# A change to a kernel

A Trainium2 kernel in Tile for eight cores. Each change is traced through the code before it is run; then its result is given, and at the end why.

## The inputs

From the reference program:

~~~python
D_MODEL = 1024
BATCH = 1
SEQ = 256
DEPTH = 1
GRID_W = 64
CTX_LEN = 256
MIX_WIDTH = D_MODEL // 2
HEAD_DIM = 64
GQA_HEADS = MIX_WIDTH // HEAD_DIM
GQA_KV_HEADS = GQA_HEADS // 4
NA_HEADS = MIX_WIDTH // HEAD_DIM
NA_WIN_ROWS = 8
NA_WIN_COLS = 16
FOURIER_WIDTH = MIX_WIDTH
FOURIER_GROUPS = 4
FOURIER_GROUP_DIM = FOURIER_WIDTH // FOURIER_GROUPS
CONV_WIDTH = MIX_WIDTH
CONV_KERNEL = 31
N_BRANCHES = 4
N_EXPERTS = 16
N_EXPERT_GROUPS = 4
EXPERTS_PER_GROUP = N_EXPERTS // N_EXPERT_GROUPS
TOP_K = 2
EXPERT_FF = D_MODEL // 2
Q_BLOCK = 128
ROPE_THETA = 10000.0
EPS = 1e-6
ATTN_SCALE = HEAD_DIM ** -0.5
GQA_Q_WIDTH = GQA_HEADS * HEAD_DIM
GQA_KV_WIDTH = GQA_KV_HEADS * HEAD_DIM
NA_WIDTH = NA_HEADS * HEAD_DIM
PROJ_SIZES = (GQA_Q_WIDTH, GQA_KV_WIDTH, GQA_KV_WIDTH, NA_WIDTH, NA_WIDTH, NA_WIDTH,
              FOURIER_WIDTH, 2 * CONV_WIDTH, N_BRANCHES * D_MODEL)
PROJ_SPLITS = tuple(int(v) for v in np.cumsum(PROJ_SIZES)[:-1])
def setup_float32(seed: int = 0) -> dict:
    key = jax.random.key(0)
    ks = jax.random.split(key, 22)
    D = D_MODEL
    def nrm(k, shape, std):
        return jax.random.normal(k, shape, jnp.float32) * std
    return {
        "x": nrm(ks[0], (BATCH, SEQ, D), 1.0),
        "c": nrm(ks[1], (BATCH, D), 1.0),
        "ctx": nrm(ks[2], (BATCH, CTX_LEN, D), 1.0),
        "c_ctx": nrm(ks[3], (D,), 1.0),
        "w_mod": nrm(ks[4], (DEPTH, D, 6 * D), 0.5 * D ** -0.5),
        "b_mod": nrm(ks[5], (DEPTH, 6 * D), 0.02),
        "norm1_g": 1.0 + nrm(ks[6], (DEPTH, D), 0.02),
        "norm2_g": 1.0 + nrm(ks[7], (DEPTH, D), 0.02),
        "w_in": nrm(ks[8], (DEPTH, D, IN_WIDTH), D ** -0.5),
        "q_norm_g": 1.0 + nrm(ks[9], (DEPTH, HEAD_DIM), 0.02),
        "k_norm_g": 1.0 + nrm(ks[10], (DEPTH, HEAD_DIM), 0.02),
        "na_rpb": nrm(ks[11], (DEPTH, NA_HEADS, 2 * NA_WIN_ROWS - 1, 2 * NA_WIN_COLS - 1), 0.02),
        "conv_w": nrm(ks[12], (DEPTH, CONV_KERNEL, CONV_WIDTH), CONV_KERNEL ** -0.5),
        "conv_b": nrm(ks[13], (DEPTH, CONV_WIDTH), 0.01),
        "conv_norm_g": 1.0 + nrm(ks[14], (DEPTH, CONV_WIDTH), 0.02),
        "w_branch": nrm(ks[15], (DEPTH, N_BRANCHES, MIX_WIDTH, D), MIX_WIDTH ** -0.5),
        "w_out": nrm(ks[16], (DEPTH, D, D), D ** -0.5),
        "w_router": nrm(ks[17], (D, N_EXPERTS), D ** -0.5),
        "router_bias": nrm(ks[18], (N_EXPERTS,), 0.01),
        "w_expert_gu": nrm(ks[19], (DEPTH, N_EXPERTS, D, 2 * EXPERT_FF), D ** -0.5),
        "w_expert_down": nrm(ks[20], (DEPTH, N_EXPERTS, EXPERT_FF, D), EXPERT_FF ** -0.5),
        "final_norm_g": 1.0 + nrm(ks[21], (D,), 0.02),
    }
def setup_float32(seed=0):
    import zlib
    import numpy as np
    out = dict(_drawn_inputs(seed))
    spreads = {}
    factors = {'norm1_g': 5.516,
     'q_norm_g': 5.938,
     'k_norm_g': 8.0,
     'na_rpb': 64.0,
     'conv_b': 28.343,
     'conv_norm_g': 38.879,
     'final_norm_g': 7.511,
     'norm2_g': 7.797,
     'router_bias': 3.606}
    for name, (base, spread) in spreads.items():
        noise = np.random.default_rng([zlib.crc32(name.encode()), seed]).standard_normal(out[name].shape)
        drawn = base * np.exp(spread * noise) if base else spread * noise
        out[name] = __import__('jax').numpy.asarray(drawn.astype(out[name].dtype))
    for name, factor in factors.items():
        out[name] = (out[name] * factor).astype(out[name].dtype)
    return out
def setup_inputs():
    return {k: jnp.asarray(v).astype(jnp.bfloat16) for k, v in setup_float32(0).items()}
~~~

## The kernel

This version passes the check below. Parts that the changes do not touch are left out, as marked.

~~~python
import numpy as np
import ml_dtypes
from concourse import mybir
import concourse.bass as bass
BF = mybir.dt.bfloat16
F32 = mybir.dt.float32
A = mybir.AluOpType
F = mybir.ActivationFunctionType
X = mybir.AxisListType.X
G8 = [list(range(8))]
W8 = ("core_a", "core_b", "hbm")
EPS = 1e-6
NEG = -1e30
def input_shard_spec():
    return {
        "x": (None, W8, None),
        "ctx": (None, W8, None),
        "c": (None, W8),
        "c_ctx": (W8,),
        "w_mod": (None, W8, None),
        "na_rpb": (None, W8, None, None),
        "conv_w": (None, None, W8),
        "conv_b": (None, W8),
        "conv_norm_g": (None, W8),
        "w_branch": (None, None, None, W8),
        "w_expert_gu": (None, W8, None, None),
        "w_expert_down": (None, W8, None, None),
    }
def _consts():
    bf = ml_dtypes.bfloat16
    c = {}
    i64 = np.eye(64)
    dup = np.block([[i64, i64], [i64, i64]])
    rev = np.zeros((128, 128))
    for a in range(2):
        for q in range(64):
            rev[a * 64 + q, a * 64 + 63 - q] = 1.0
    c["cb"] = np.concatenate([np.eye(128), rev, dup, np.ones((128, 128))], 1).astype(bf)
    t = np.arange(256)
    inv = 10000.0 ** (-np.arange(16, dtype=np.float64) / 16)
    ang = np.concatenate([(t // 64)[:, None] * inv, (t % 64)[:, None] * inv], -1)
    cos, sin = np.cos(ang), np.sin(ang)
    cd = np.repeat(cos, 2, axis=1)
    sd = np.stack([-sin, sin], -1).reshape(256, 64)
    rope = np.stack([cd, sd], 1).reshape(2, 128, 2, 64).transpose(1, 0, 2, 3).reshape(128, 256).astype(np.float32)
    th = 2 * np.pi * ((t[:, None] * t[None, :]) % 256) / 256
    cs = np.concatenate([np.cos(th)[:, 0:129], np.sin(th)[:, 0:129]], 1)
    c["dftl"] = cs.reshape(2, 128, 258).transpose(1, 0, 2).reshape(128, 516).astype(np.float32)
    d = np.arange(128)
    td = 2 * np.pi * ((d[:, None] * d[None, :]) % 128) / 128
    sc = 1.0 / np.sqrt(256 * 128)
    hv = []
    for h in range(2):
        cc = np.cos(td)[:, h * 64:h * 64 + 64] * sc
        ss = -np.sin(td)[:, h * 64:h * 64 + 64] * sc
        hv.append(np.concatenate([cc, cc, ss, ss], 1))
    c["dftd"] = np.concatenate(hv, 0).astype(np.float32)
    m = np.full((64, 64), NEG)
    for q in range(64):
        s = min(max(q - 8, 0), 48)
        m[63 - q, s:s + 16] = 0.0
    c["fcs"] = np.concatenate([rope, np.concatenate([m, m], 0)], 1).astype(np.float32)
    return c
def kernel(tc, ins, outs):
    nc = tc.nc
    V, S, P, T, SP = nc.vector, nc.scalar, nc.gpsimd, nc.tensor, nc.sync
    K = {k: nc.inline_tensor(v, name="k_" + k) for k, v in _consts().items()}
    pid = nc.sync.partition_id()
    ET = mybir.EngineType
    with tc.sbuf_pool(name="sb", bufs=1) as sb, tc.psum_pool(name="ps", bufs=8) as pp, \
            tc.manual_schedule(engines={ET.PE, ET.SP, ET.Pool, ET.DVE, ET.Activation}):
        n_ = [0]
        TAGS = {}
        for grp in (["wgu0", "OR"], ["YY", "wgu1"], ["wm2", "wd1"], ["wq", "wd0"], ["hr1", "wo0"], ["HT00", "msd"],
                    ["xn", "gt"], ["dftl", "act"], ["junk", "f1s"], ["Pb00", "u"], ["Pb01", "uhl"],
                    ["Pb10", "x1"], ["Pb11", "h2"], ["QK0", "xo"], ["QK1", "x2"], ["QK2", "gd"], ["QK3", "gb"],
                    ["PT0", "ob"], ["hf0", "zt"], ["hf1", "zth"], ["zs", "zy"], ["hs00", "h2b"], ["hs01", "h2l"],
                    ["GC", "zb0"], ["dftd", "xT"], ["GS", "yfn"], ["QB0", "gz0"], ["QB1", "gz1"], ["QB2", "gz2"], ["QB3", "gz3"]):
            for g in grp:
                TAGS[g] = "T_" + grp[0]
        def st(shape, dt=F32, name=None):
            n_[0] += 1
            name = name or f"t{n_[0]}"
            if name in TAGS:
                return sb.tile(shape, dt, name=name, tag=TAGS[name])
            return sb.tile(shape, dt, name=name)
        def pt(shape, dt=F32):
            n_[0] += 1
            return pp.tile(shape, dt, name=f"p{n_[0]}", tag="ps")
        def bc(ap, pos, shape):
            return ap.unsqueeze(pos).to_broadcast(shape)
        def after(dst, src):
            P.tensor_copy(dst, src)
        cf = st([128, 2], BF, "cf")
        SP.dma_start(out=cf[:, 0:1], in_=ins["c"].rearrange("o p -> p o"))
        P.dma_start(out=cf[:, 1:2], in_=ins["c_ctx"][:].unsqueeze(1))
        wm1 = st([128, 2048], BF, "wm1")
        SP.dma_start(out=wm1[:], in_=ins["w_mod"][0, :, 0:2048])
        xs = st([64, 1024], BF, "xs")
        S.dma_start(out=xs[0:32, :], in_=ins["x"][0])
        S.dma_start(out=xs[32:64, :], in_=ins["ctx"][0])
        cb = st([128, 512], BF, "cb")
        identb, revb, dupb, onesb = (cb[:, i * 128:(i + 1) * 128] for i in range(4))
        va = st([64, 128], BF, "va")
        SP.dma_start(out=va[0:48, :], in_=ins["b_mod"][0].rearrange("(r f) -> r f", f=128))
        for i, nm in enumerate(["norm1_g", "norm2_g"]):
            SP.dma_start(out=va[48 + 8 * i:56 + 8 * i, :], in_=ins[nm][0].rearrange("(r f) -> r f", f=128))
        SP.dma_start(out=cb[:, 0:128], in_=K["cb"][:, 0:128])
        win = ins["w_in"][0].rearrange("(k p) f -> p k f", p=128)
        wq = st([128, 8, 6, 64], BF, "wq")
        wab = st([128, 8, 256], BF, "wab")
        SP.dma_start(out=wq[:, :, 0, :], in_=win[:, :, bass.ds(pid * 64, 64)])
        for i in range(2):
            SP.dma_start(out=wq[:, :, 2 + 2 * i, :], in_=win[:, :, bass.ds((pid // 4) * 64 + (512 + 128 * i), 64)])
        for i in range(3):
            SP.dma_start(out=wq[:, :, 1 + 2 * i, :], in_=win[:, :, bass.ds(pid * 64 + (768 + 512 * i), 64)])
        fcs = st([128, 320], F32, "fcs")
        gqk = st([128, 2, 64], BF, "gqk")
# ... lines 119 to 123 left out
        V.memset(epst[:], EPS)
        dmy = st([128, 4], F32, "dmy")
        S.activation(dmy[:, 0:1], epst[:], F.Tanh)
        onesf = st([128, 128], F32, "onesf")
        V.memset(onesf[:], 1.0)
# ... lines 129 to 131 left out
        V.memset(jk[:], 0.0)
        def warm(n, dst=None):
            jp = pt([128, 512])
            for _ in range(n):
                T.matmul(jp[:], jk[:, 0:128], jk[:], start=True, stop=True)
        warm(6)
        Zh = st([128, 288], BF, "Zh")
        Zl = st([128, 288], BF, "Zl")
        V.memset(Zh[:], 0.0)
        V.memset(Zl[:], 0.0)
        mr = st([128, 8, 32], F32, "mr")
        hr = [[st([128, 8, 8, 32], BF, f"hr0{l}") for l in range(2)]]
        hr1 = st([128, 2, 8, 8, 32], BF, "hr1")
        hr.append([hr1[:, 0], hr1[:, 1]])
        zqr = st([128, 8, 2], F32, "zqr")
        mr2 = st([128, 8, 32], F32, "mr2")
        YY = st([128, 4, 8, 256], BF, "YY")
        ur = st([128, 8, 32], F32, "ur")
        HM = st([128, 2, 8, 4, 32], BF, "HM")
        GR = st([128, 8, 64], BF, "GR")
        mrv = st([128, 2048], BF, "mrv")
        outs1 = [mr[:], hr[0][0][:], hr[0][1][:], hr1[:], zqr[:], mr2[:], YY[:], ur[:], HM[:], GR[:], mrv[:]]
        with tc.collective(replica_groups=G8, shared_outs=outs1, sems=19) as cc:
            sem = list(cc.sems)
            def allgather(dst, src, i):
                cc.remote_dma_broadcast_einops(dst, src, remote_sem=sem[i], repeat="R p f -> S p R f")
            def alltoall(dst, src, i):
                cc.remote_dma_broadcast_einops(dst, src, remote_sem=sem[i], rearrange="R p S f -> S p R f")
            cth = st([128, 2])
            S.activation(cth[:], cf[:], F.Tanh, scale=0.5)
            csil = st([128, 2])
            c4 = st([128, 2, 2], BF)
            V.scalar_tensor_tensor(out=c4[:, 0, :], in0=cth[:], scalar=1.0, in1=cf[:], op0=A.add, op1=A.mult)
            V.scalar_tensor_tensor(out=csil[:], in0=cth[:], scalar=1.0, in1=cf[:], op0=A.add, op1=A.mult)
            V.tensor_tensor(out=c4[:, 1, :], in0=csil[:], in1=c4[:, 0, :], op=A.subtract)
            c4f = c4[:].rearrange("p l s -> p (l s)")
            mp = pt([128, 16, 2, 2])
            for i in range(16):
                T.matmul(mp[:, i].rearrange("p l s -> p (l s)"), wm1[:, i * 128:(i + 1) * 128], c4f, start=True, stop=True)
            vps = pt([128, 64], BF)
            T.transpose(vps[:], va[:], identb[0:64, 0:64])
            warm(3)
            xn = st([64, 1024], F32, "xn")
            junk = st([64, 1024], BF, "junk")
# ... lines 176 to 178 left out
            m1 = st([128, 16, 2], F32, "m1")
            V.tensor_reduce(m1[:], mp[:].rearrange("p t l s -> p t s l"), axis=X, op=A.add)
            allgather(mr[:], m1[:].rearrange("p t s -> p (t s)"), 0)
            ms = st([64, 1])
            V.tensor_tensor(out=ms[:], in0=ssq[:, 0:1], in1=ssq[:, 1:2], op=A.add)
            V.tensor_scalar(ms[:], ms[:], 1.0 / 1024, EPS, op0=A.mult, op1=A.add)
            rs = st([64, 1])
            P.tensor_tensor(out=rs[:], in0=ms[:], in1=mhalf[0:64, 0:1], op=A.pow)
            identf = st([128, 128], F32, "identf")
            V.tensor_copy(identf[:], identb)
            vc = st([128, 64], F32, "vc")
            V.tensor_copy(vc[:], vps[:])
            bp1 = st([128, 48], F32, "bp1")
            V.tensor_copy(bp1[:], vc[:, 0:48])
            for k in (1, 4):
                V.tensor_scalar(bp1[:, 8 * k:8 * k + 8], vc[:, 8 * k:8 * k + 8], 1.0, None, op0=A.add)
            V.tensor_scalar(xn[:, 0:576], xs[:, 0:576], rs[:], None, op0=A.mult)
            S.mul(xn[:, 576:1024], xs[:, 576:1024], rs[:])
            xnp = pt([128, 8, 2, 32])
            for k in range(8):
                T.transpose(xnp[:, k].rearrange("p s j -> p (s j)"), xn[:, k * 128:(k + 1) * 128], identf[0:64, 0:64])
            warm(8)
            cc.wait_inc(sem[0], 16, acquire=[mr[:]])
            mred = st([128, 16, 2], F32, "mred")
            V.tensor_reduce(mred[:].rearrange("p t s -> p (t s)"), mr[:].rearrange("p r f -> p f r"), axis=X, op=A.add)
            Am = st([128, 8, 2])
            V.scalar_tensor_tensor(out=Am[:], in0=mred[:, 8:16, :], scalar=0.5, in1=bc(bp1[:, 8:16], 2, [128, 8, 2]), op0=A.mult, op1=A.add)
            V.tensor_tensor(out=Am[:], in0=Am[:], in1=bc(vc[:, 48:56], 2, [128, 8, 2]), op=A.mult)
            Bm = st([128, 8, 2])
            V.scalar_tensor_tensor(out=Bm[:], in0=mred[:, 0:8, :], scalar=0.5, in1=bc(bp1[:, 0:8], 2, [128, 8, 2]), op0=A.mult, op1=A.add)
            for s in range(2):
                hf = st([128, 8, 32], F32, f"hf{s}")
# ... lines 211 to 219 left out
            HT = [[st([128, 16, 4, 32], BF, f"HT{s}{t}") for t in range(2)] for s in range(2)]
            def fill(s, l):
                for t in range(2):
                    V.tensor_copy(HT[s][t][:, 8 * l:8 * l + 8], hr[s][l][:, 4 * t:4 * t + 4].rearrange("p r k j -> p k r j"))
            def lhs(s, t, l, k):
                return HT[s][t][:, l * 8 + k].rearrange("p r j -> p (r j)")
            def proj(dst, w, s, t, ls):
                for l in ls:
                    for k in range(8):
                        T.matmul(dst, lhs(s, t, l, k), w(k), start=(l == 0 and k == 0), stop=(l == 1 and k == 7))
            cc.wait_inc(sem[1], 16, acquire=[hr[0][0][:]])
            fill(0, 0)
            Px = [pt([128, 384]) for _ in range(2)]
# ... lines 233 to 236 left out
            proj(Px[1][:], wqx, 0, 1, [0])
            cc.wait_inc(sem[2], 16, acquire=[hr[0][1][:]])
            SP.dma_start(out=fcs[:], in_=K["fcs"][:])
            SP.dma_start(out=gqk[:, 0, :], in_=ins["q_norm_g"][0].partition_broadcast(128))
# ... lines 241 to 261 left out
            GC = st([128, 2, 2, 64], F32, "GC")
            GS = st([128, 2, 2, 64], F32, "GS")
# ... lines 264 to 268 left out
            proj(Px[1][:], wqx, 0, 1, [1])
            cc.wait_inc(sem[3], 16, acquire=[hr[1][0][:]])
            fill(1, 0)
            cc.wait_inc(sem[4], 16, acquire=[hr[1][1][:]])
            fill(1, 1)
            wm2 = st([128, 4096], BF, "wm2")
# ... lines 275 to 286 left out
            VV = st([128, 4, 2, 132], BF, "VV")
            V.memset(VV[:, :, :, 64:65], 1.0)
            QK = [st([128, 4, 64], F32, f"QK{t}") for t in range(4)]
            QB = [st([128, 2, 5, 64], BF, f"QB{t}") for t in range(4)]
# ... lines 291 to 293 left out
            def take_v(t, vsrc):
                S.copy(VV[:, t, :, 0:64], vsrc)
                V.tensor_tensor(out=VV[:, t, :, 66:130], in0=vsrc, in1=VV[:, t, :, 0:64], op=A.subtract)
            def split(t):
                i0 = 0 if t < 2 else 1
                src = QK[t][:].rearrange("p (i h) c -> p h i c", h=2)[:, :, i0:2]
                hi = QB[t][:, :, 0:4:2][:, :, i0:2]
                lo = QB[t][:, :, 1::3][:, :, i0:2]
                V.tensor_copy(hi, src)
                V.tensor_tensor(out=lo, in0=src, in1=hi, op=A.subtract)
                S.copy(QB[t][:, :, 3], QB[t][:, :, 2])
            def qk_transposes(t):
                ts = slice(t * 128, t * 128 + 128)
                for h in range(2):
                    if t < 2:
                        T.transpose(qtp[:, h, ts], QB[t][:, h, 0:2].rearrange("p a c -> p (a c)"), identb)
                    T.transpose(khp[:, h, ts], QB[t][:, h, 2:4].rearrange("p a c -> p (a c)"), identb)
                    T.transpose(klp[:, h, ts], QB[t][:, h, 4], identb)
# ... lines 312 to 360 left out
            def proj_a(t):
                pa = pt([128, 256])
                proj(pa[:], wqa, 0, t, [0, 1])
                return pa
            def glu(pa):
                th = st([128, 64])
                S.activation(th[:], pa[:, 64:128], F.Tanh, scale=0.5)
                z = st([128, 2, 64])
                V.scalar_tensor_tensor(out=z[:], in0=bc(th[:], 1, [128, 2, 64]), scalar=1.0, in1=bc(pa[:, 0:64], 1, [128, 2, 64]), op0=A.add, op1=A.mult)
                S.copy(fu[:, len(z2)], pa[:, 128:256])
                z2.append(z)
# ... lines 372 to 397 left out
            def scores(hd, t):
# ... lines 399 to 409 left out
                return sp_
            def softmax(hd, t, sp_):
                nm = st([128, 1])
                V.reduce_max(nm[:], sp_[:], axis=X, negate=True)
                Pb[hd, t] = st([128, 512], BF, f"Pb{hd}{t}")
                S.activation(Pb[hd, t][:], sp_[:], F.Exp, bias=nm[:])
# ... lines 416 to 440 left out
            def load_wo(h, c):
                SP.dma_start(out=wo[h][:, c:c + 2], in_=ins["w_out"][0].rearrange("(k p) d -> p k d", p=128)[:, 4 * h + c:4 * h + c + 2])
# ... lines 443 to 450 left out
            gps = {}
            def gate(n, l):
                if l == 0 and n % 2 == 0:
                    gps[n // 2] = pt([128, 2, 256])
                gp = gps[n // 2]
                for k in range(8):
                    T.matmul(gp[:, n % 2].rearrange("p (r j) -> p r j", r=8), wg[:, k, n], hr[0][l][:, :, k, :], start=(l == 0 and k == 0), stop=(l == 1 and k == 7))
                if l == 1 and n % 2 == 1:
                    S.activation(gt[:, n - 1:n + 1], gp[:], F.Tanh, scale=0.5)
            zps = {}
            def zmul(n):
                zps[n] = pt([128, 256])
                for r in range(8):
                    T.matmul(zps[n][:], wb[:, n, r], YY[:, n, r], start=(r == 0), stop=(r == 7))
            def gated(n):
                w = st([128, 256], F32, f"gz{n}")
                V.scalar_tensor_tensor(out=w[:], in0=gt[:, n], scalar=1.0, in1=zps[n][:], op0=A.add, op1=A.mult)
                return w
            PTs = [st([128, 4, 256], BF, f"PT{hd}") for hd in range(2)]
            def ptrans(hd, t):
                pT = pt([128, 4, 128], BF)
                for k in range(4):
                    T.transpose(pT[:, k], Pb[hd, t][:, k * 128:k * 128 + 128], identb)
                (V.tensor_copy if t == 0 else S.copy)(PTs[hd][:, :, t * 128:t * 128 + 128], pT[:])
            yy = {}
            def pv(hd, t):
                yp = pt([128, 66])
                for k in range(4):
                    pk = PTs[hd][:, k, t * 128:t * 128 + 128]
                    T.matmul(yp[:, 0:65], pk, VV[:, k, hd, 0:65], start=(k == 0), stop=False)
                    T.matmul(yp[:, 0:64], pk, VV[:, k, hd, 66:130], start=False, stop=(k == 3))
                rd = st([128, 1])
                V.reciprocal(rd[:], yp[:, 64:65])
                yy[hd, t] = st([128, 2, 64], BF)
                S.mul(yy[hd, t][:, 0], yp[:, 0:64], rd[:])
                return yp, rd
            def pv_lo(hd, t, yp, rd):
                V.scalar_tensor_tensor(out=yy[hd, t][:, 1], in0=yp[:, 0:64], scalar=rd[:], in1=yy[hd, t][:, 0], op0=A.mult, op1=A.subtract)
# ... lines 489 to 491 left out
            f1s = st([128, 258], F32, "f1s")
            S.copy(f1s[:], f1[:])
            gate(2, 0)
            gate(2, 1)
            zq = pt([128, 2])
            for t in range(2):
                T.matmul(zq[:, t:t + 1], zsb[:, t * 128:t * 128 + 128], onesb[:, 0:1], start=True, stop=True)
            zqs = st([128, 2], F32, "zqs")
            V.tensor_copy(zqs[:], zq[:])
            allgather(zqr[:], zqs[:], 5)
            after(wo[0][0:1, 2, 0:1], zqs[0:1, 0:1])
            load_wo(0, 2)
            load_wo(1, 0)
            load_wo(1, 2)
            ptrans(0, 0)
            ptrans(0, 1)
            cc.wait_inc(sem[5], 16, acquire=[zqr[:]])
            zss = st([128, 2])
            V.tensor_reduce(zss[:], zqr[:].rearrange("p r f -> p f r"), axis=X, op=A.add)
            V.tensor_scalar(zss[:], zss[:], 1.0 / 512, EPS, op0=A.mult, op1=A.add)
            zr = st([128, 2])
            P.tensor_tensor(out=zr[:], in0=zss[:], in1=mhalf[:, 0:2], op=A.pow)
            def emit_y(n, src):
                y = st([128, 256], BF, f"y{n}")
                V.tensor_copy(y[:], src)
                V.tensor_tensor(out=y[64:128, :], in0=src[64:128], in1=y[64:128, :], op=A.subtract)
                allgather(YY[:, n], y[:], 7 + n)
            f2 = pt([128, 2, 129])
            for i in range(2):
                T.matmul(f2[:, i], dftd[:, i * 128:i * 128 + 128], f1s[:, i * 129:i * 129 + 129], start=True, stop=True)
            fq = st([128, 129])
            S.copy(fq[:], f2[:, 1])
            yfn = st([128, 256], F32, "yfn")
            V.tensor_tensor(out=yfn[:, 0:129], in0=f2[:, 0], in1=fq[:], op=A.add)
            up = yfn[:, 129:256]
            down_ = bass.AP(up.tensor, up.offset + 126, [list(up.ap[0]), [-1, 127]])
            V.tensor_tensor(out=down_, in0=f2[:, 0, 1:128], in1=fq[:, 1:128], op=A.subtract)
            zrh = st([128, 2], BF)
            V.tensor_copy(zrh[:], zr[:])
            zrl = st([128, 2])
            V.tensor_tensor(out=zrl[:], in0=zr[:], in1=zrh[:], op=A.subtract)
            dzs = st([128, 2, 2, 128], BF, "dzs")
            for t in range(2):
                for l, zz in enumerate((zr, zrl)):
                    V.tensor_scalar(dzs[:, t, l], identb, zz[:, t:t + 1], None, op0=A.mult)
            emit_y(2, yfn[:])
            wr = st([128, 8, 16], BF, "wr")
            SP.dma_start(out=wr[:], in_=ins["w_router"].rearrange("(k p) e -> p k e", p=128))
            rbias = st([32, 16], BF, "rbias")
            SP.dma_start(out=rbias[:], in_=ins["router_bias"][:].partition_broadcast(32))
            ptrans(1, 0)
            ptrans(1, 1)
            gate(3, 0)
            zrb = pt([128, 256])
            for t in range(2):
                for l in range(2):
                    T.matmul(zrb[:, t * 128:t * 128 + 128], onesb, dzs[:, t, l], start=(l == 0), stop=(l == 1))
            zt = st([128, 256], F32, "zt")
            V.scalar_tensor_tensor(out=zt[:], in0=zb[:], scalar=vcb[:, 9:10], in1=zrb[:], op0=A.mult, op1=A.mult)
            zth = st([128, 256], F32, "zth")
            S.activation(zth[:], zt[:], F.Tanh, scale=0.5)
            zy = st([128, 256], F32, "zy")
            V.scalar_tensor_tensor(out=zy[:], in0=zth[:], scalar=1.0, in1=zt[:], op0=A.add, op1=A.mult)
            pvs = {}
            for hd in range(2):
                for t in range(2):
                    pvs[hd, t] = pv(hd, t)
            for hd in range(2):
                for t in range(2):
                    pv_lo(hd, t, *pvs[hd, t])
            V.tensor_scalar(zy[:], zy[:], 0.5, None, op0=A.mult)
            emit_y(3, zy[:])
            gate(3, 1)
            gate(0, 0)
            gate(0, 1)
            yT = [pt([128, 256], BF) for _ in range(2)]
            for hd in range(2):
                for t in range(2):
                    T.transpose(yT[hd][:, t * 128:t * 128 + 128], yy[hd, t][:].rearrange("p a b -> p (a b)"), identb)
                y = st([128, 256], BF, f"y{hd}")
                V.tensor_copy(y[:], yT[hd][:])
                allgather(YY[:, hd], y[:], 7 + hd)
            mp2 = pt([128, 32, 4])
            for i in range(32):
                T.matmul(mp2[:, i], wm2[:, i * 128:(i + 1) * 128], c4f, start=True, stop=True)
            m2 = st([128, 32], F32, "m2")
            V.tensor_reduce(m2[:], mp2[:].rearrange("p t (l s) -> p t s l", s=2)[:, :, 0, :], axis=X, op=A.add)
            allgather(mr2[:], m2[:], 6)
            wgu = [st([128, 8, 1024], BF, f"wgu{e}") for e in range(2)]
            wd = [st([128, 4, 1024], BF, f"wd{e}") for e in range(2)]
            def load_gu(e, h):
                SP.dma_start(out=wgu[e][:, 4 * h:4 * h + 4], in_=ins["w_expert_gu"][0, e].rearrange("(k p) d -> p k d", p=128)[:, 4 * h:4 * h + 4])
            def load_d(e):
                SP.dma_start(out=wd[e][:], in_=ins["w_expert_down"][0, e].rearrange("(k p) d -> p k d", p=128))
            after(wgu[0][0:1, 0, 0:1], m2[0:1, 0:1])
            load_gu(0, 0)
            for l in range(2):
                gate(1, l)
            xtp = pt([128, 8, 32], BF)
            for k in range(8):
                T.transpose(xtp[:, k], xs[0:32, k * 128:(k + 1) * 128], identb[0:32, 0:32])
            xT = st([128, 8, 32], F32, "xT")
            S.copy(xT[:], xtp[:])
            S.activation(dmy[:, 1:2], gt[:, 1, 0:1], F.Sqrt, scale=0.0)
            cc.wait_inc(sem[9], 16, acquire=[YY[:, 2]])
            zmul(2)
            uacc = gated(2)
            cc.wait_inc(sem[10], 16, acquire=[YY[:, 3]])
            zmul(3)
            g0z = gated(3)
            V.tensor_tensor(out=uacc[:], in0=uacc[:], in1=g0z[:], op=A.add)
            cc.wait_inc(sem[7], 16, acquire=[YY[:, 0]])
            zmul(0)
            g0z = gated(0)
            V.tensor_tensor(out=uacc[:], in0=uacc[:], in1=g0z[:], op=A.add)
            cc.wait_inc(sem[8], 16, acquire=[YY[:, 1]])
            cc.wait_inc(sem[6], 16, acquire=[mr2[:]])
            zmul(1)
            g1z = gated(1)
# ... lines 611 to 622 left out
            V.tensor_tensor(out=A2[:], in0=md[:, 16:24], in1=vc[:, 56:64], op=A.mult)
            cc.wait_inc(sem[11], 16, acquire=[ur[:]])
            uhl = st([128, 8, 2, 32], BF, "uhl")
            V.tensor_copy(uhl[:, 0:4, 0], ur[:, 0:4])
# ... lines 627 to 634 left out
            def x1_part(m, l):
                V.scalar_tensor_tensor(out=x1[:, m], in0=yo[m][:, l], scalar=g1c[:, m:m + 1], in1=(xT if l else x1)[:, m], op0=A.mult, op1=A.add)
                if l == 0:
                    S.activation(q[:, m], x1[:, m], F.Square)
# ... lines 639 to 660 left out
            for h in range(2):
# ... lines 662 to 664 left out
                allgather(HM[:, h].rearrange("p r k j -> p r (k j)"), h2b[:, kk].rearrange("p k j -> p (k j)"), (12, 16)[h])
            V.tensor_tensor(out=h2[:], in0=h2[:], in1=bc(sh2c, 2, [128, 8, 32]), op=A.add)
            h2l = st([128, 8, 32], BF, "h2l")
            V.tensor_tensor(out=h2l[:], in0=h2[:], in1=h2b[:], op=A.subtract)
# ... lines 669 to 673 left out
            se = st([32, 16])
            V.tensor_scalar(se[:], lp[:], -80.0, None, op0=A.max)
            S.activation(se[:], se[:], F.Exp, scale=-1.0)
            V.tensor_scalar(se[:], se[:], 1.0, None, op0=A.add)
            V.reciprocal(sc[:], se[:])
            sel = st([32, 4, 4])
# ... lines 680 to 693 left out
            BIG = 1e30
# ... lines 695 to 702 left out
            V.tensor_scalar(pen[:], gm[:, 0:4], BIG, -BIG, op0=A.not_equal, op1=A.mult)
            selm = st([32, 4, 4])
            V.tensor_tensor(out=selm[:], in0=sel[:], in1=bc(pen[:], 2, [32, 4, 4]), op=A.add)
            sf = selm[:].rearrange("p a b -> p (a b)")
            t8 = st([32, 8])
            V.max(out=t8[:], in_=sf)
            r8b = st([32, 8])
            V.memset(r8b[:], 3e38)
            V.tensor_copy(r8b[:, 0:2], t8[:, 0:2])
            em = st([32, 16])
            V.match_replace(out=em[:], in_to_replace=r8b[:], in_values=sf, imm_value=BIG)
            gw = st([32, 16])
            gsum = st([32, 1])
            V.scalar_tensor_tensor(out=gw[:], in0=em[:], scalar=BIG, in1=sc[:], op0=A.is_equal, op1=A.mult)
            V.tensor_reduce(gsum[:], gw[:], axis=X, op=A.add)
            gr = st([32, 1])
            V.reciprocal(gr[:], gsum[:])
            V.tensor_scalar(gw[:], gw[:], gr[:], None, op0=A.mult)
            gd = st([32, 16, 32], BF, "gd")
            V.tensor_tensor(out=gd[:], in0=bc(identf[0:32, 0:32], 1, [32, 16, 32]), in1=bc(gw[:], 2, [32, 16, 32]), op=A.mult)
            warm(3)
            cc.wait_inc(sem[12], 16, acquire=[HM[:, 0]])
            act = st([128, 8, 256], BF, "act")
            abs_ = {}
            def gu(e, i, halves=(0, 1)):
                if 0 in halves:
                    abs_[e, i] = pt([128, 2, 256])
                ab = abs_[e, i]
                order = [(h, 4 * kh + k) for kh in halves for h in range(2) for k in range(4)] if len(halves) == 1 else [(h, k) for h in range(2) for k in range(8)]
                for h, k in order:
                    st_ = k == 0 and (h == 0 or len(halves) == 2)
                    T.matmul(ab[:, h].rearrange("p (r j) -> p r j", r=8), wgu[e][:, k, h * 512 + i * 128:h * 512 + i * 128 + 128], HM[:, k // 4, :, k % 4, :], start=st_, stop=(k == 7 and (h == 1 or len(halves) == 2)))
            def gact(e, i):
                ab = abs_[e, i]
                gate = GR[:, :, e * 32:e * 32 + 32]
                sg = sb.tile([128, 256], F32, name="sg", bufs=2)
                S.activation(sg[:], ab[:, 0], F.Tanh, scale=0.5)
                t1 = sb.tile([128, 256], F32, name="ta", bufs=2)
                V.scalar_tensor_tensor(out=t1[:], in0=sg[:], scalar=1.0, in1=ab[:, 0], op0=A.add, op1=A.mult)
                t2 = sb.tile([128, 256], F32, name="tb", bufs=2)
                V.tensor_tensor(out=t2[:].rearrange("p (r j) -> p r j", r=8), in0=ab[:, 1].rearrange("p (r j) -> p r j", r=8), in1=gate, op=A.mult)
                V.tensor_tensor(out=act[:, e * 4 + i], in0=t1[:], in1=t2[:], op=A.mult)
            for i in range(3):
                gu(0, i, (0,))
            cc.wait_inc(sem[16], 16, acquire=[HM[:, 1]])
            after(wgu[1][0:1, 0, 0:1], HM[0:1, 1, 0, 0, 0:1])
            load_gu(1, 0)
            load_gu(1, 1)
            for i in range(3):
                gu(0, i, (1,))
            gbp = pt([128, 512])
            T.matmul(gbp[:], onesb[0:32, :], gd[:].rearrange("p a b -> p (a b)"), start=True, stop=True)
            gb = st([128, 8, 64], BF, "gb")
            S.mul(gb[:].rearrange("p a b -> p (a b)"), gbp[:], 0.5)
            alltoall(GR[:], gb[:], 13)
            cc.wait_inc(sem[13], 16, acquire=[GR[:]])
            after(wd[0][0:1, 0, 0:1], GR[0:1, 0, 0:1])
            load_d(0)
            load_d(1)
            gu(0, 3)
            for i in range(4):
                gact(0, i)
            for i in range(4):
                gu(1, i)
                gact(1, i)
            S.activation(dmy[:, 3:4], abs_[1, 3][:, 0, 0:1], F.Sqrt, scale=0.0)
            msd = st([128, 2048], BF, "msd")
            parts = [(0, 4), (4, 7), (7, 8)]
            msp, mrp = ([t[:, a * 256:b * 256].rearrange("p (r f) -> p r f", r=8) for a, b in parts] for t in (msd, mrv))
            dps = {}
            def down(m, js):
                if m not in dps:
                    dps[m] = pt([128, 256])
                for j in js:
                    T.matmul(dps[m][:], wd[j // 4][:, j % 4, m * 128:m * 128 + 128], act[:, j], start=(j == 0), stop=(j == 7))
            for m in range(3):
                down(m, range(7))
            for m in range(8):
                down(m, [7] if m < 3 else range(8))
                src = dps[m][:].rearrange("p (r j) -> p r j", r=8)
                pi = 0 if m < 4 else 1 if m < 7 else 2
                o = (m - parts[pi][0]) * 32
                dst = msp[pi][:, :, o:o + 32]
                if m % 2 == 1:
                    S.mul(dst, src, g2c[:, m:m + 1])
                else:
                    V.tensor_scalar(dst, src, g2c[:, m:m + 1], None, op0=A.mult)
                if m + 1 == parts[pi][1]:
                    alltoall(mrp[pi], msp[pi], (14, 15, 18)[pi])
            cc.wait_inc(sem[14], 16, acquire=[mrp[0]])
            mo = [pt([128, 32 * (b - a)]) for a, b in parts]
            x2 = st([128, 8, 32], F32, "x2")
            q = st([128, 8, 32])
            xo = st([128, 8, 32], BF, "xo")
            op_ = [pt([32, 512], BF) for _ in range(2)]
            qp = pt([32, 1])
            def merge(h):
                hs_ = slice(*parts[h])
                for r in range(8):
                    T.matmul(mo[h][:], identb, mrp[h][:, r], start=(r == 0), stop=(r == 7))
                V.tensor_tensor(out=x2[:, hs_], in0=mo[h][:].rearrange("p (m j) -> p m j", j=32), in1=x1[:, hs_], op=A.add)
                S.activation(q[:, hs_], x2[:, hs_], F.Square)
                V.tensor_tensor(out=xo[:, hs_], in0=x2[:, hs_], in1=bc(vcb[:, hs_], 2, [128, parts[h][1] - parts[h][0], 32]), op=A.mult)
            def turn(h):
                for m in range(*parts[h]):
                    T.transpose(op_[m // 4][:, m % 4 * 128:m % 4 * 128 + 128], xo[:, m], identb)
            def qsum(h):
                for m in range(*parts[h]):
                    T.matmul(qp[:], q[:, m], onesf[:, 0:1], start=(m == 0), stop=(m == 7))
            merge(0)
            warm(1)
            cc.wait_inc(sem[15], 16, acquire=[mrp[1]])
            merge(1)
            turn(0)
            qsum(0)
            cc.wait_inc(sem[18], 16, acquire=[mrp[2]])
            merge(2)
            turn(1)
# ... lines 821 to 823 left out
        OR = st([32, 2, 8, 512], BF, "OR")
        with tc.collective(replica_groups=G8, shared_outs=[OR[:]], sems=2) as cc:
            sr = st([32, 1])
            S.activation(sr[:], qp[:], F.Sqrt, bias=epst[0:32], scale=1.0 / 1024)
            rf = st([32, 1])
            V.reciprocal(rf[:], sr[:])
            ob = st([32, 1024], BF, "ob")
            S.mul(ob[:, 0:512], op_[0][:], rf[:])
            V.tensor_scalar(ob[:, 512:1024], op_[1][:], rf[:], None, op0=A.mult)
            for h in (1, 0):
                cc.remote_dma_broadcast_einops(OR[:, h], ob[:, h * 512:h * 512 + 512], remote_sem=cc.sems[h], repeat="R p f -> S p R f")
            for h, eng in ((1, SP), (0, S)):
                cc.wait_inc(cc.sems[h], 16, acquire=[OR[:, h]])
                eng.dma_start(out=outs[0][0].rearrange("(r j) d -> j r d", j=32)[:, :, h * 512:h * 512 + 512], in_=OR[:, h])
~~~

## The check

Each version is built for the chip and then run in the instruction-level simulator with its race detector on. The run must end, and the outputs must be finite and agree with the reference within bounds. A version can fail by a data race, a semaphore race, a deadlock, NaN or inf, wrong values, a read of memory that it has not written, or a refusal by the build. The simulator fills memory that was never written with NaN and refuses most reads of bytes that still belong to an earlier tile. Tile gives a tile its slot at its first write; tiles of one tag take their slots in the order in which the code first writes them, while other ready work may be reordered; a deadlock over slots is found when the kernel is built.

## Change 1, to the kernel above

~~~diff
--- before.py
+++ after.py
@@ -43,6 +43,11 @@
     cd = np.repeat(cos, 2, axis=1)
     sd = np.stack([-sin, sin], -1).reshape(256, 64)
     rope = np.stack([cd, sd], 1).reshape(2, 128, 2, 64).transpose(1, 0, 2, 3).reshape(128, 256).astype(np.float32)
+    bl = np.zeros((8, 32, 128))
+    for r in range(8):
+        bl[r, :, 32 * (r % 4):32 * (r % 4) + 32] = np.eye(32)
+    c["blk"] = bl.reshape(256, 128).astype(np.float32)
+    c["slot"] = np.concatenate([np.triu(np.ones((128, 128)), 1), np.tile(np.arange(256) - 256, (128, 1))], 1).astype(bf)
     th = 2 * np.pi * ((t[:, None] * t[None, :]) % 256) / 256
     cs = np.concatenate([np.cos(th)[:, 0:129], np.sin(th)[:, 0:129]], 1)
     c["dftl"] = cs.reshape(2, 128, 258).transpose(1, 0, 2).reshape(128, 516).astype(np.float32)
@@ -75,7 +80,8 @@
                     ["xn", "gt"], ["dftl", "act"], ["junk", "f1s"], ["Pb00", "u"], ["Pb01", "uhl"],
                     ["Pb10", "x1"], ["Pb11", "h2"], ["QK0", "xo"], ["QK1", "x2"], ["QK2", "gd"], ["QK3", "gb"],
                     ["PT0", "ob"], ["hf0", "zt"], ["hf1", "zth"], ["zs", "zy"], ["hs00", "h2b"], ["hs01", "h2l"],
-                    ["GC", "zb0"], ["dftd", "xT"], ["GS", "yfn"], ["QB0", "gz0"], ["QB1", "gz1"], ["QB2", "gz2"], ["QB3", "gz3"]):
+                    ["GC", "zb0"], ["dftd", "xT"], ["GS", "yfn"], ["QB0", "gz0"], ["QB1", "gz1"], ["QB2", "gz2"], ["QB3", "gz3"],
+                    ["wg", "wgx"], ["wb", "wbx"], ["wab", "wax"], ["HT01", "selx"]):
             for g in grp:
                 TAGS[g] = "T_" + grp[0]
         def st(shape, dt=F32, name=None):
@@ -148,10 +154,11 @@
         YY = st([128, 4, 8, 256], BF, "YY")
         ur = st([128, 8, 32], F32, "ur")
         HM = st([128, 2, 8, 4, 32], BF, "HM")
-        GR = st([128, 8, 64], BF, "GR")
+        GR = st([128, 8, 32], BF, "GR")
+        GT = st([128, 8, 1], F32, "GT")
         mrv = st([128, 2048], BF, "mrv")
-        outs1 = [mr[:], hr[0][0][:], hr[0][1][:], hr1[:], zqr[:], mr2[:], YY[:], ur[:], HM[:], GR[:], mrv[:]]
-        with tc.collective(replica_groups=G8, shared_outs=outs1, sems=19) as cc:
+        outs1 = [mr[:], hr[0][0][:], hr[0][1][:], hr1[:], zqr[:], mr2[:], YY[:], ur[:], HM[:], GR[:], GT[:], mrv[:]]
+        with tc.collective(replica_groups=G8, shared_outs=outs1, sems=20) as cc:
             sem = list(cc.sems)
             def allgather(dst, src, i):
                 cc.remote_dma_broadcast_einops(dst, src, remote_sem=sem[i], repeat="R p f -> S p R f")
@@ -539,6 +546,11 @@
             SP.dma_start(out=wr[:], in_=ins["w_router"].rearrange("(k p) e -> p k e", p=128))
             rbias = st([32, 16], BF, "rbias")
             SP.dma_start(out=rbias[:], in_=ins["router_bias"][:].partition_broadcast(32))
+            blk = st([32, 128], F32, "blk")
+            SP.dma_start(out=blk[:], in_=K["blk"][bass.ds(pid * 32, 32), :])
+            slot = st([128, 384], BF, "slot")
+            SP.dma_start(out=slot[:], in_=K["slot"][:])
+            trib, slotb = slot[:, 0:128], slot[:, 128:384]
             ptrans(1, 0)
             ptrans(1, 1)
             gate(3, 0)
@@ -718,12 +730,25 @@
             gr = st([32, 1])
             V.reciprocal(gr[:], gsum[:])
             V.tensor_scalar(gw[:], gw[:], gr[:], None, op0=A.mult)
-            gd = st([32, 16, 32], BF, "gd")
-            V.tensor_tensor(out=gd[:], in0=bc(identf[0:32, 0:32], 1, [32, 16, 32]), in1=bc(gw[:], 2, [32, 16, 32]), op=A.mult)
+            gd = st([32, 8, 32], BF, "gd")
+            V.tensor_tensor(out=gd[:], in0=bc(identf[0:32, 0:32], 1, [32, 8, 32]), in1=bc(gw[:, 0::2], 2, [32, 8, 32]), op=A.mult)
             warm(3)
             cc.wait_inc(sem[12], 16, acquire=[HM[:, 0]])
-            act = st([128, 8, 256], BF, "act")
+            act = st([128, 4, 256], BF, "act")
             abs_ = {}
+            wgx = st([128, 2, 8, 256], BF, "wgx")
+            HMc, HK = wgx[:, 0], wgx[:, 1].rearrange("p k (t c) -> p t k c", t=2)
+            wbx = st([128, 4096], BF, "wbx")
+            zadd = wbx[:, 0:2048].rearrange("p (m f) -> p m f", m=8)
+            HC = wbx[:, 2048:3072].rearrange("p (k f) -> p k f", k=8)
+            zs = wbx[:, 3072:4096]
+            selx = st([128, 2048], BF, "selx")
+            Sel, Selg = (selx[:, a * 256:a * 256 + 256].rearrange("p (t f) -> p t f", t=2) for a in (0, 1))
+            SelT = selx[:, 512:768]
+            act1 = selx[:, 768:1280].rearrange("p (i f) -> p i f", i=4)
+            act2 = selx[:, 1280:1792].rearrange("p (i f) -> p i f", i=4)
+            SelT2 = selx[:, 1792:2048]
+            P.memset(zadd, 0.0)
             def gu(e, i, halves=(0, 1)):
                 if 0 in halves:
                     abs_[e, i] = pt([128, 2, 256])
@@ -734,61 +759,150 @@
                     T.matmul(ab[:, h].rearrange("p (r j) -> p r j", r=8), wgu[e][:, k, h * 512 + i * 128:h * 512 + i * 128 + 128], HM[:, k // 4, :, k % 4, :], start=st_, stop=(k == 7 and (h == 1 or len(halves) == 2)))
             def gact(e, i):
                 ab = abs_[e, i]
-                gate = GR[:, :, e * 32:e * 32 + 32]
                 sg = sb.tile([128, 256], F32, name="sg", bufs=2)
                 S.activation(sg[:], ab[:, 0], F.Tanh, scale=0.5)
                 t1 = sb.tile([128, 256], F32, name="ta", bufs=2)
                 V.scalar_tensor_tensor(out=t1[:], in0=sg[:], scalar=1.0, in1=ab[:, 0], op0=A.add, op1=A.mult)
                 t2 = sb.tile([128, 256], F32, name="tb", bufs=2)
-                V.tensor_tensor(out=t2[:].rearrange("p (r j) -> p r j", r=8), in0=ab[:, 1].rearrange("p (r j) -> p r j", r=8), in1=gate, op=A.mult)
-                V.tensor_tensor(out=act[:, e * 4 + i], in0=t1[:], in1=t2[:], op=A.mult)
+                V.tensor_tensor(out=t2[:].rearrange("p (r j) -> p r j", r=8), in0=ab[:, 1].rearrange("p (r j) -> p r j", r=8), in1=GR[:], op=A.mult)
+                V.tensor_tensor(out=act[:, i], in0=t1[:], in1=t2[:], op=A.mult)
+            def pick(dst, sel_, h):
+                hp_ = pt([128, 4, 128])
+                for k in range(4):
+                    for t in range(2):
+                        T.matmul(hp_[:, k], HK[:, t, 4 * h + k], sel_[:, t], start=(t == 0), stop=(t == 1))
+                (S.copy if h == 0 else V.tensor_copy)(dst[:, 4 * h:4 * h + 4], hp_[:])
+            def gu1(i, hc):
+                ab = pt([128, 2, 128])
+                for h in range(2):
+                    for k in range(8):
+                        T.matmul(ab[:, h], wgu[1][:, k, h * 512 + i * 128:h * 512 + i * 128 + 128], hc[:, k], start=(k == 0), stop=(k == 7))
+                return ab
+            def gact1(ab, dst):
+                sg = sb.tile([128, 128], F32, name="sg1", bufs=2)
+                S.activation(sg[:], ab[:, 0], F.Tanh, scale=0.5)
+                t1 = sb.tile([128, 128], F32, name="ta1", bufs=2)
+                V.scalar_tensor_tensor(out=t1[:], in0=sg[:], scalar=1.0, in1=ab[:, 0], op0=A.add, op1=A.mult)
+                V.tensor_tensor(out=dst, in0=t1[:], in1=ab[:, 1], op=A.mult)
+            def selmat(c):
+                for t in range(2):
+                    V.tensor_scalar(Sel[:, t], slotb[:, c * 128:c * 128 + 128], pm[:, t:t + 1], None, op0=A.is_equal)
+            def selmat_g(c, dst):
+                for t in range(2):
+                    V.tensor_scalar(Selg[:, t], Sel[:, t], gt2[:, t:t + 1], None, op0=A.mult)
+                sp_ = pt([128, 256], BF)
+                for t in range(2):
+                    T.transpose(sp_[:, t * 128:t * 128 + 128], Selg[:, t], identb)
+                S.copy(dst, sp_[:])
+            def zdown(h, a1, dst):
+                zp = pt([128, 512])
+                for j in range(4):
+                    T.matmul(zp[:], a1[:, j], wd[1][:, j, h * 512:h * 512 + 512], start=(j == 0), stop=(j == 3))
+                S.copy(dst[:, h * 512:h * 512 + 512], zp[:])
+            for h in range(2):
+                if h:
+                    cc.wait_inc(sem[16], 16, acquire=[HM[:, 1]])
+                    after(wgu[1][0:1, 0, 0:1], HM[0:1, 1, 0, 0, 0:1])
+                    load_gu(1, 0)
+                    load_gu(1, 1)
+                    load_d(0)
+                    load_d(1)
+                else:
+                    warm(3)
+                    cc.wait_inc(sem[12], 16, acquire=[HM[:, 0]])
+                S.copy(HMc[:, 4 * h:4 * h + 4].rearrange("p k (r j) -> p k r j", r=8), HM[:, h].rearrange("p r k j -> p k r j"))
             for i in range(3):
                 gu(0, i, (0,))
-            cc.wait_inc(sem[16], 16, acquire=[HM[:, 1]])
-            after(wgu[1][0:1, 0, 0:1], HM[0:1, 1, 0, 0, 0:1])
-            load_gu(1, 0)
-            load_gu(1, 1)
-            for i in range(3):
-                gu(0, i, (1,))
-            gbp = pt([128, 512])
+            for t in range(2):
+                tp = pt([128, 8, 128], BF)
+                for k in range(8):
+                    T.transpose(tp[:, k], HMc[:, k, t * 128:t * 128 + 128], identb)
+                if t == 0:
+                    S.copy(HK[:, 0], tp[:])
+                else:
+                    tp1 = tp
+            gp = pt([128, 8])
+            T.matmul(gp[:], blk[:], gw[:, 1::2], start=True, stop=True)
+            gps = st([128, 8, 1])
+            V.tensor_scalar(gps[:, :, 0], gp[:], 0.5, None, op0=A.mult)
+            alltoall(GT[:], gps[:], 19)
+            V.tensor_copy(HK[:, 1], tp1[:])
+            gu(0, 0, (1,))
+            gbp = pt([128, 256])
             T.matmul(gbp[:], onesb[0:32, :], gd[:].rearrange("p a b -> p (a b)"), start=True, stop=True)
-            gb = st([128, 8, 64], BF, "gb")
+            gb = st([128, 8, 32], BF, "gb")
             S.mul(gb[:].rearrange("p a b -> p (a b)"), gbp[:], 0.5)
             alltoall(GR[:], gb[:], 13)
+            gu(0, 1, (1,))
+            cc.wait_inc(sem[19], 16, acquire=[GT[:]])
+            gt2 = st([128, 2])
+            V.tensor_reduce(gt2[:], GT[:].rearrange("p (t a) o -> p t (a o)", t=2), axis=X, op=A.add)
+            rA = st([128, 2], BF)
+            V.tensor_scalar(rA[:], gt2[:], 0.0, None, op0=A.is_gt)
+            pos = pt([128, 3])
+            T.matmul(pos[:, 0:2], trib, rA[:], start=True, stop=False)
+            T.matmul(pos[:, 1:3], onesb, rA[:, 0:1].to_broadcast([128, 2]), start=False, stop=False)
+            T.matmul(pos[:, 2:3], onesb, rA[:, 1:2], start=False, stop=True)
+            pm = st([128, 2])
+            V.scalar_tensor_tensor(out=pm[:], in0=rA[:], scalar=-256.0, in1=pos[:, 0:2], op0=A.mult, op1=A.add)
+            selmat(0)
+            ci = st([1, 1], mybir.dt.int32, "ci")
+            V.tensor_copy(ci[:], pos[0:1, 2:3])
+            gu(0, 2, (1,))
+            for h in range(2):
+                pick(HC, Sel, h)
             cc.wait_inc(sem[13], 16, acquire=[GR[:]])
-            after(wd[0][0:1, 0, 0:1], GR[0:1, 0, 0:1])
-            load_d(0)
-            load_d(1)
             gu(0, 3)
+            selmat_g(0, SelT)
             for i in range(4):
                 gact(0, i)
             for i in range(4):
-                gu(1, i)
-                gact(1, i)
-            S.activation(dmy[:, 3:4], abs_[1, 3][:, 0, 0:1], F.Sqrt, scale=0.0)
+                gact1(gu1(i, HC), act1[:, i])
+            cr = nc.values_load(ci[:], engines=[ET.PE, ET.DVE, ET.Activation, ET.Pool, ET.SP], min_val=0, max_val=256)
+            with tc.If(cr > 128):
+                wax = st([128, 2048], BF, "wax")
+                HC2 = wax[:, 0:1024].rearrange("p (k f) -> p k f", k=8)
+                zs2 = wax[:, 1024:2048]
+                selmat(1)
+                selmat_g(1, SelT2)
+                for h in range(2):
+                    pick(HC2, Sel, h)
+                for i in range(4):
+                    gact1(gu1(i, HC2), act2[:, i])
+                for h in range(2):
+                    zdown(h, act2, zs2)
+                for m in range(8):
+                    zp = pt([128, 256])
+                    T.matmul(zp[:], zs2[:, m * 128:m * 128 + 128], SelT2, start=True, stop=True)
+                    V.tensor_scalar(zadd[:, m], zp[:], g2c[:, m:m + 1], None, op0=A.mult)
+            S.activation(dmy[:, 3:4], act1[:, 3, 0:1], F.Sqrt, scale=0.0)
             msd = st([128, 2048], BF, "msd")
             parts = [(0, 4), (4, 7), (7, 8)]
             msp, mrp = ([t[:, a * 256:b * 256].rearrange("p (r f) -> p r f", r=8) for a, b in parts] for t in (msd, mrv))
             dps = {}
-            def down(m, js):
-                if m not in dps:
-                    dps[m] = pt([128, 256])
-                for j in js:
-                    T.matmul(dps[m][:], wd[j // 4][:, j % 4, m * 128:m * 128 + 128], act[:, j], start=(j == 0), stop=(j == 7))
-            for m in range(3):
-                down(m, range(7))
-            for m in range(8):
-                down(m, [7] if m < 3 else range(8))
+            def down(m):
+                dps[m] = pt([128, 256])
+                for j in range(4):
+                    T.matmul(dps[m][:], wd[0][:, j, m * 128:m * 128 + 128], act[:, j], start=(j == 0), stop=False)
+            def spread(m):
+                T.matmul(dps[m][:], zs[:, m * 128:m * 128 + 128], SelT, start=False, stop=True)
                 src = dps[m][:].rearrange("p (r j) -> p r j", r=8)
                 pi = 0 if m < 4 else 1 if m < 7 else 2
                 o = (m - parts[pi][0]) * 32
-                dst = msp[pi][:, :, o:o + 32]
-                if m % 2 == 1:
-                    S.mul(dst, src, g2c[:, m:m + 1])
-                else:
-                    V.tensor_scalar(dst, src, g2c[:, m:m + 1], None, op0=A.mult)
+                V.scalar_tensor_tensor(out=msp[pi][:, :, o:o + 32], in0=src, scalar=g2c[:, m:m + 1], in1=zadd[:, m].rearrange("p (r j) -> p r j", r=8), op0=A.mult, op1=A.add)
                 if m + 1 == parts[pi][1]:
                     alltoall(mrp[pi], msp[pi], (14, 15, 18)[pi])
+            down(0)
+            down(1)
+            for h in range(2):
+                zdown(h, act1, zs)
+            down(2)
+            spread(0)
+            spread(1)
+            for m in range(3, 8):
+                down(m)
+                spread(m - 1)
+            spread(7)
             cc.wait_inc(sem[14], 16, acquire=[mrp[0]])
             mo = [pt([128, 32 * (b - a)]) for a, b in parts]
             x2 = st([128, 8, 32], F32, "x2")
~~~

### Trace

1. The diff, in order:
   - Constants gain `blk` (256x128 fp32) and `slot` (128x384 bf16).
   - Tags pair `wg/wgx`, `wb/wbx`, `wab/wax`, `HT01/selx`.
   - `GR` shrinks to [128,8,32]; `GT` [128,8,1] fp32 joins the shared outputs; `sems` goes from 19 to 20.
   - `blk` and `slot` are loaded by SP.
   - `gd` covers even experts only; `act` keeps four blocks.
   - `wgx`, `wbx` and `selx` are carved into views; Pool zeroes `zadd`.
   - `gact` uses `GR[:]`; helpers `pick`, `gu1`, `gact1`, `selmat`, `selmat_g`, `zdown` are added.
   - A loop over `h` waits on sem[12] and sem[16], loads weights and copies `HM` into `HMc`.
   - The second expert becomes compacted, with `tc.If(cr > 128)` for the overflow; the down projection becomes `down` plus `spread`.

2. Constants. Row `pid*32 + j` of `blk` has its one at column `32*(pid%4)+j`, so `T.matmul(gp[:], blk[:], gw[:, 1::2], ...)` puts a core's 32 token weights at those partitions and zeros elsewhere. Contraction is 32 and both operands are fp32 in SBUF. `slot` holds a strict upper triangle and the integers -256 to -1, all exact in bf16. Both tiles are DMA-written under those names before their reads.

3. `GT`. `alltoall(GT[:], gps[:], 19)` uses index 19, the last of 20. Source [128,8,1] matches `R p S f`, and the destination is [128,R,1]. `(t a)` groups R 0-3 and R 4-7, so `gt2[:,0]` covers tokens 0-127 and `gt2[:,1]` tokens 128-255. Each sum has one non-zero contributor per partition. Odd columns of `gw` are experts 2S+1, matching `wgu[1]`; even ones feed `GR`. The wait on sem[19] occurs once. Closed.

4. `pos`. Does the three-column accumulation lose a partial sum? The first matmul starts with columns 0:2, clears the bank's bits and writes. The second covers columns 1:3: column 1 adds, column 2 has a clear bit and overwrites. The third adds to column 2. By the Trainium skill's PSUM page, a matmul without `first_mm` overwrites where the bit is clear and adds where set. Results: prefix counts for both halves, and the total. `pm` is position minus 256 for a chosen token and non-negative otherwise, so `is_equal` against slots -256 to -1 picks only chosen ones. The arithmetic of `pos` closes.

5. Views. `HMc` and `HK` are the two 2048-element halves of `wgx`. `wbx`: 2048 + 1024 + 1024 = 4096. `selx`: 256+256+256+512+512+256 = 2048. No overlaps. `HC` is written by `pick` for h=0 and h=1 before `gu1`; `zs` by `zdown` before `spread(0)`; `zadd` by the Pool memset, in SBUF, so the Pool bar on PSUM does not apply. `SelT2`, `act2` and `zs2` are read only inside the `If` that writes them.

6. Banks. `hp_` [128,4,128] fp32, `zp` [128,512] fp32 and `tp` [128,8,128] bf16 are each 2048 bytes, one bank. Do eight `ps` slots run out? Three `abs_` tiles stay live to `gact`; `tp`, `tp1`, `gp`, `gbp`, `pos` make eight, and `tp`'s copy on S, `tp1`'s on V and `gp`'s on V need no later slot. Later `abs_[0,3]` makes four held, still leaving room. In the tail `down(0)`, `down(1)`, two `zp` and `down(2)` make five. No cycle appears there.

7. Name reuse: `gps = st(...)` rebinds the dictionary that `gate` reads, but the last call, `gate(1, l)`, comes earlier. The new `gp` and `zs` are bound before their new reads. `wgx` is first written after `wg`'s last gate matmul, and `wbx` after `zmul(1)`.

8. The removed sequence and its waits. The context lines kept by the diff are `warm(3)` and `cc.wait_inc(sem[12], 16, acquire=[HM[:, 0]])`, just above `act = st(...)`. The added loop runs h=0 first, takes the `else`, and issues `warm(3)` and `cc.wait_inc(sem[12], 16, acquire=[HM[:, 0]])` again. Is sem[12] incremented twice? The only source is `allgather(HM[:, h]..., (12, 16)[h])`: index 12 once at h=0, 16 once at h=1. Other indices in the printed code are 0, 5 to 10, 13, 14, 15, 18 and 19; 1 to 4 and 11 are each waited once, with their sends left out.

9. Counts. In the passing kernel, every sem is met by one `wait_inc(..., 16)` per gather, so one gather delivers 16 on each core. After the change sem[12] receives 16 in total, while two waits ask for an increment of 16 each. Read by its name, `wait_inc` takes an increment: the first consumes 16, and the second asks for a further 16, a total of 32. No second `HM[:, 0]` gather exists, so the count stays at 16 on all eight cores.

10. Could the second wait be idempotent, a mere `>= 16`? The passing code waits only once on each visible sem, so it does not decide; the Trainium skill does not say how this call keeps count. Under an absolute reading it would return at once. Under the incremental reading, nothing after it can run: `HMc` needs that acquire, `GT` and `GR` exchanges follow it, and every core stalls at the same place.

11. The remaining places, briefly. `load_d(0)` and `load_d(1)` lose their Pool marker, but their old tenants `wq` and `wm2` end with the projections and `mp2`, well before. `cr` is loaded from `ci`, written by V beforehand, on all five engines. In the overflow path 256 slots bound the count, and `Sel` and `Selg` are rewritten after `SelT` and `HC` are made. `spread` adds into a group opened by `down` in its own bank, and `stop=True` closes it. The arithmetic holds.

12. Weighing. The arithmetic, banks and views close. The fault found is the doubled wait on sem[12], with 16 delivered against 32 asked for. It is independent of schedule if each call claims its own increment, and it comes before any new output is formed. The forecast is a hang at the second wait, found by the build or by the simulator stopping. The residual doubt is the call's counting rule.

Verdict before the run: it deadlocks (chance of passing: 13 in 100).

### Result

The version deadlocked.

~~~text
concourse.bass_interp.DeadlockException: Deadlock detected!
 Core 2 deadlocked waiting for Sem113 (collective_12_88), sem=16 is_ge 32 in instruction I-3198
 Core 2 deadlocked waiting for Sem113 (collective_12_88), sem=16 is_ge 32 in instruction I-3199
~~~

## Why change 1 failed

Another version passed the same check. Against the failing version:

~~~diff
--- before.py
+++ after.py
@@ -807,9 +807,6 @@
                     load_gu(1, 1)
                     load_d(0)
                     load_d(1)
-                else:
-                    warm(3)
-                    cc.wait_inc(sem[12], 16, acquire=[HM[:, 0]])
                 S.copy(HMc[:, 4 * h:4 * h + 4].rearrange("p k (r j) -> p k r j", r=8), HM[:, h].rearrange("p r k j -> p k r j"))
             for i in range(3):
                 gu(0, i, (0,))
@@ -841,7 +838,8 @@
             V.tensor_scalar(rA[:], gt2[:], 0.0, None, op0=A.is_gt)
             pos = pt([128, 3])
             T.matmul(pos[:, 0:2], trib, rA[:], start=True, stop=False)
-            T.matmul(pos[:, 1:3], onesb, rA[:, 0:1].to_broadcast([128, 2]), start=False, stop=False)
+            for col in (1, 2):
+                T.matmul(pos[:, col:col + 1], onesb, rA[:, 0:1], start=False, stop=False)
             T.matmul(pos[:, 2:3], onesb, rA[:, 1:2], start=False, stop=True)
             pm = st([128, 2])
             V.scalar_tensor_tensor(out=pm[:], in0=rA[:], scalar=-256.0, in1=pos[:, 0:2], op0=A.mult, op1=A.add)
~~~

The change announces sem[12] twice: `cc.wait_inc(sem[12], 16, acquire=[HM[:, 0]])` stays above `act = st(...)`, and the `else:` arm of the new `for h in range(2):` loop repeats it at h=0. The deciding rule is a settled fact about the tool: the call, as written here, executes nothing. It declares that 16 more will arrive, and later accesses to the acquired buffer wait for the declared total.

Both declarations come before the first reader of `HM[:, 0]`, the `S.copy(HMc[...` at h=0 and then the `gu(0, i, (0,))` matmuls, so those readers wait for 16 + 16 = 32.

Only `allgather(HM[:, h]..., (12, 16)[h])` at h=0 feeds index 12: 8 senders add 2 each, 16 in all. That gives "sem=16 is_ge 32". I-3198 and I-3199 are likely two of these readers; the message does not name their code.

The passing kernel had the first declaration only. The repair deletes the `else:` arm, leaving one declaration of 16 for one gather, so it cures the fault. It also splits the `to_broadcast` matmul into `pos` into two; that touches no semaphore, and the runs shown do not tell whether it was needed. The build gave a program whose wait no increment can meet, so a chip would hang too (not run).

The trace in hindsight. The forecast was right. Steps 8 and 9 decided it: one gather of 16 against two announcements, 32 in total.

Step 9, "the first consumes 16, and the second asks for a further 16": nothing is consumed. Both calls only declare, and every reader of `HM[:, 0]` follows both, so each needs 32.

Step 12, "a hang at the second wait": that call holds no engine; the readers of `HM[:, 0]` stall, `S.copy` first in code order.

Step 10 left the counting rule open; "is_ge 32" settles it as a running total. Its "nothing after it can run" goes too far: only the accesses to `HM[:, 0]`, and what depends on them or queues behind them, stall. The Pool marker that reads `HM[0:1, 1, 0, 0, 0:1]` and the loads of `wgu[1]` do not need that count.

To carry over. When a block that reads a gathered buffer is moved or rewritten, add up every `wait_inc` on each semaphore, surviving context lines included, against what its sends deliver.
